# A change to a kernel

A Trainium2 kernel in Tile. Each change is traced through the code before it is run; then its result is given, and at the end why.

## The inputs

From the reference program:

~~~python
D_MODEL = 1024
BATCH = 1
SEQ = 1024
DEPTH = 1
FOX_HEADS = 8
FOX_HEAD_DIM = 64
FOX_WIDTH = FOX_HEADS * FOX_HEAD_DIM
RET_HEADS = 4
RET_HEAD_DIM = 128
RET_WIDTH = RET_HEADS * RET_HEAD_DIM
MIX_WIDTH = FOX_WIDTH + RET_WIDTH
D_FF = 4 * D_MODEL
Q_BLOCK = 128
RET_CHUNK = 128
ROPE_BASE = 10000.0
EPS = 1e-6
N_MOD = 6
IN_COLS = 4 * FOX_WIDTH + FOX_HEADS + 4 * RET_WIDTH
kernel_name = "hybrid_fox_retention_adaln_block"
_drawn_inputs = setup_inputs
def setup_inputs(seed: int = 0) -> dict:
    key = jax.random.key(seed)
    ks = jax.random.split(key, 16)
    nrm = jax.random.normal
    f32 = jnp.float32
    return {
        "x": nrm(ks[0], (BATCH, SEQ, D_MODEL), f32),
        "c": nrm(ks[1], (BATCH, D_MODEL), f32),
        "w_ada": nrm(ks[2], (DEPTH, D_MODEL, N_MOD * D_MODEL), f32) * (0.5 * D_MODEL ** -0.5),
        "b_ada": nrm(ks[3], (DEPTH, N_MOD * D_MODEL), f32) * 0.02,
        "w_in": nrm(ks[4], (DEPTH, D_MODEL, IN_COLS), f32) * D_MODEL ** -0.5,
        "b_forget": 2.0 + 0.5 * nrm(ks[5], (DEPTH, FOX_HEADS), f32),
        "q_norm_gain": 1.0 + 0.05 * nrm(ks[6], (DEPTH, FOX_HEAD_DIM), f32),
        "k_norm_gain": 1.0 + 0.05 * nrm(ks[7], (DEPTH, FOX_HEAD_DIM), f32),
        "fox_out_gain": 1.0 + 0.05 * nrm(ks[8], (DEPTH, FOX_HEADS, FOX_HEAD_DIM), f32),
        "ret_out_gain": 1.0 + 0.05 * nrm(ks[9], (DEPTH, RET_HEADS, RET_HEAD_DIM), f32),
        "w_out": nrm(ks[10], (DEPTH, MIX_WIDTH, D_MODEL), f32) * MIX_WIDTH ** -0.5,
        "w_mlp_in": nrm(ks[11], (DEPTH, D_MODEL, D_FF), f32) * D_MODEL ** -0.5,
        "w_mlp_out": nrm(ks[12], (DEPTH, D_FF, D_MODEL), f32) * D_FF ** -0.5,
    }
def setup_inputs(seed=0):
    import zlib
    import numpy as np
    out = dict(_drawn_inputs(seed))
    spreads = {}
    factors = {'b_forget': 2.821,
     'q_norm_gain': 8.0,
     'k_norm_gain': 8.0,
     'fox_out_gain': 8.0,
     'ret_out_gain': 8.0}
    for name, (base, spread) in spreads.items():
        noise = np.random.default_rng([zlib.crc32(name.encode()), seed]).standard_normal(out[name].shape)
        drawn = base * np.exp(spread * noise) if base else spread * noise
        out[name] = __import__('jax').numpy.asarray(drawn.astype(out[name].dtype))
    for name, factor in factors.items():
        out[name] = (out[name] * factor).astype(out[name].dtype)
    return out
~~~

## The kernel

This version passes the check below. Parts that the changes do not touch are left out, as marked.

~~~python
import math
from contextlib import ExitStack
import numpy as np
import concourse.bass as bass
import concourse.tile as tile
from concourse import mybir
from concourse.masks import make_identity
from concourse._compat import with_exitstack
F32 = mybir.dt.float32
F32R = mybir.dt.float32r
AF = mybir.ActivationFunctionType
ALU = mybir.AluOpType
AX = mybir.AxisListType
PSUM = bass.MemoryType.PSUM
DRAM = bass.MemoryType.DRAM
P = 128
S = 1024
D = 1024
NT = S // P
NK = D // P
FH, FD = 8, 64
RH, RD = 4, 128
FW = FH * FD
RW = RH * RD
DFF = 4 * D
EPS = 1e-6
OFF_FL = 4 * FW
OFF_R = OFF_FL + FH
CH = 512
NEG = -3.0e38
GAMMA = [1.0 - 2.0 ** (-5.0 - h) for h in range(RH)]
def _log1p_coefs(deg=10):
    k = np.arange(200)
    node = 0.5 + 0.5 * np.cos(np.pi * (k + 0.5) / 200)
    p = np.polynomial.chebyshev.Chebyshev.fit(node, np.log1p(node) / node, deg, domain=[0, 1])
    return [float(v) for v in p.convert(kind=np.polynomial.Polynomial).coef]
# ... lines 37 to 56 left out
):
    nc = tc.nc
    V, A, G, T, Q = nc.vector, nc.scalar, nc.gpsimd, nc.tensor, nc.sync
    cp = ctx.enter_context(tc.tile_pool(name="cp", bufs=1))
    wp = ctx.enter_context(tc.tile_pool(name="wp", bufs=1))
    dp = ctx.enter_context(tc.tile_pool(name="dp", bufs=1, space=DRAM))
    def tagged(tag, bufs):
        def make(shape, name, dt=F32):
            return wp.tile(shape, dt, tag=tag, name=name, bufs=bufs)
        return make
    s8 = tagged("s8", 18)
    mr = tagged("mr", 2)
    f4 = tagged("f4", 5)
    raw = tagged("raw", 2)
    ra = tagged("ra", 1)
    t2 = tagged("t2", 3)
    r2 = tagged("r2", 4)
    def f32(ap):
        return ap.bitcast(F32)
    ident = cp.tile([P, P], F32, name="ident")
    make_identity(nc, ident)
    tri = cp.tile([P, P], F32, name="tri")
    G.memset(tri, 1.0)
    G.affine_select(out=tri, in_=tri, compare_op=ALU.is_ge, fill=0.0, base=0, pattern=[[1, P]], channel_multiplier=-1)
    sm = cp.tile([P, 210], F32, name="sm")
    used = [0]
    def cols(n):
        used[0] += n
        return sm[:, used[0] - n : used[0]]
# ... lines 86 to 94 left out
    def mod(m, k):
        return mcol[:, 8 * m + k : 8 * m + k + 1]
    rows_d = dp.tile([2, D], F32, name="rows_d")
    z_d = dp.tile([FH, S], F32, name="z_d")
    lf_d = dp.tile([FH, S], F32, name="lf_d")
    nc_d = dp.tile([FH, S], F32, name="nc_d")
    gf_d = dp.tile([S, FW], F32, name="gf_d")
    mixr_d = dp.tile([NT // 2, P, 4 * CH], F32, name="mixr_d")
    x2_d = [dp.tile([P, 2 * D], F32, name=f"x2_d{n}") for n in range(4)]
    u_d = [[dp.tile([P, 4 * CH], F32, name=f"u_d{q}{n}") for n in range(4)] for q in range(4)]
    wd_d = [[dp.tile([P, 4 * CH], F32, name=f"wd_d{q}{n}") for n in range(4)] for q in range(4)]
    def rsqrt_(ap, n):
        G.tensor_tensor(ap, ap, mhalf.to_broadcast([P, n]), op=ALU.pow)
    def split_w(raw_ap, h_ap, l_ap, eng=V):
        A.copy(h_ap, raw_ap)
        eng.tensor_tensor(l_ap, raw_ap, f32(h_ap), op=ALU.subtract)
    px = ctx.enter_context(tc.tile_pool(name="px", bufs=1, space=PSUM))
    pT = ctx.enter_context(tc.tile_pool(name="pT", bufs=2, space=PSUM))
    pA = ctx.enter_context(tc.tile_pool(name="pA", bufs=1, space=PSUM))
    p1 = ExitStack()
    pb = p1.enter_context(tc.tile_pool(name="pb", bufs=4, space=PSUM))
    def xbank(name):
        return px.tile([P, CH], F32, tag="x", name=name)
    def bank(name):
        return pb.tile([P, CH], F32, tag="b", name=name)
    def tbank(name):
        return pT.tile([P, CH], F32, tag="T", name=name)
    def abank(name):
        return pA.tile([P, CH], F32, tag="A", name=name)
    turn = [tbank, tbank, abank]
    def rbank(name):
        turn.append(turn.pop(0))
        return turn[-1](name)
# ... lines 128 to 132 left out
    def load_ada_m(k):
        ada_m[k] = s8([P, 8, 2, P], f"wam{k}")
        for m in range(2):
            Q.dma_start(ada_m[k][:, :, m, :], wada_v[:, :, m * D + k * P : m * D + (k + 1) * P])
# ... lines 137 to 139 left out
    def load_x(g):
        xg[g] = s8([P, 2, D], f"x{g}")
        for i in range(2):
            Q.dma_start(xg[g][:, i, :], x_v[g][:, i, :])
    def load_first_w():
        wr = raw([P, 2, CH], "wr_first")
        Q.dma_start(wr, win_v[:, 0:2, OFF_R + 3 * RW : OFF_R + 4 * RW])
        early.append(wr)
# ... lines 148 to 155 left out
    V.tensor_tensor(c_act, c_act, c_sb, op=ALU.mult)
# ... lines 157 to 161 left out
    def ada_sum(w):
        for j in range(2):
            V.tensor_scalar(w[:, j], w[:, j], c_act[:, j : j + 1], None, op0=ALU.mult)
        for j in range(2, 8):
            a = w[:, j % 2]
            V.scalar_tensor_tensor(a, w[:, j], c_act[:, j : j + 1], a, op0=ALU.mult, op1=ALU.add)
    def ada_cols(w, ms, k, n):
        ps = xbank(f"mps{ms[0]}_{k}")
        for i, m in enumerate(ms):
            for j in range(n):
                T.matmul(ps[:, i : i + 1], w[:, j, i, :], ones, start=(j == 0), stop=(j == n - 1))
        for i, m in enumerate(ms):
            V.tensor_tensor(mod(m, k), ps[:, i : i + 1], bT[:, 8 * m + k : 8 * m + k + 1], op=ALU.add)
    def ada_stages(m, k, n):
        w = (mr if n > 1 else ra)([P, 8, n * P], f"wa{m}_{k}")
        def load():
            at = m * D + k * P
            tc.keep_in_program_order(A.dma_start(w, wada_v[:, :, at : at + n * P]))
        def sums():
            tc.keep_in_program_order(V.tensor_scalar(w[:, 0], w[:, 0], c_act[:, 0:1], None, op0=ALU.mult))
            for j in range(1, 8):
                V.scalar_tensor_tensor(w[:, 0], w[:, j], c_act[:, j : j + 1], w[:, 0], op0=ALU.mult, op1=ALU.add)
        def cols_():
            ps = xbank(f"mps{m}_{k}")
            for i in range(n):
                T.matmul(ps[:, i : i + 1], w[:, 0, i * P : (i + 1) * P], ones, start=True, stop=True)
            at = slice(8 * m + k, 8 * m + k + n)
            V.tensor_tensor(mcol[:, at], ps[:, 0:n], bT[:, at], op=ALU.add)
        return load, sums, cols_
    def norm_x(t):
        xt = xg[t // 2][:, t % 2, :]
        rr = r_x[:, t : t + 1]
        A.activation(ra([P, D], f"xsq{t}"), xt, AF.Square, accum_out=rr)
        V.tensor_scalar(rr, rr, 1.0 / D, EPS, op0=ALU.mult, op1=ALU.add)
        rsqrt_(rr, 1)
        V.tensor_scalar(xt, xt, rr, None, op0=ALU.mult)
# ... lines 198 to 208 left out
        for dst in (h32, ht[:, 0, hs]):
            A.activation(dst, tp, AF.Identity, bias=mod(0, k), scale=mod(1, k))
        V.tensor_tensor(ht[:, 1, hs], h32, f32(ht[:, 0, hs]), op=ALU.subtract)
    def load_win(k, col, name):
        wr = raw([P, 2, CH], f"wr_{name}_{k}")
        Q.dma_start(wr, win_v[:, k : k + 2, col : col + CH])
        return wr
    def proj_group(name, col, half, evac, hook=None, banks=None):
        toks = range(4 * half, 4 * half + 4)
        ps, wr = {}, None
# ... lines 219 to 233 left out
        for t in toks:
            evac(t, ps[t])
    def proj_block(name, col, evac, hook=None):
        for half in range(2):
            proj_group(name, col, half, evac, hook)
    def copy_out(t, dst, src):
        if t % 2 == 0:
            A.copy(dst, src)
        else:
            V.tensor_copy(dst, src)
    nat = {}
    def nat_tile(name, t):
        if (name, t // 4) not in nat:
            nat[name, t // 4] = s8([P, 4, CH], f"{name}{t // 4}")
        return nat[name, t // 4][:, t % 4, :]
    fox = {}
    def fox_tile(name, n):
        if (name, n) not in fox:
            fox[name, n] = s8([P, 2, NT, P], f"{name}{n}")
        return fox[name, n]
    def fox_pair_of(name, pr):
        return fox[name, pr // 2][:, pr % 2]
# ... lines 256 to 275 left out
    def evac_rope(name):
# ... lines 277 to 295 left out
        return go
    def pinned(dst, src):
        tc.keep_in_program_order(Q.dma_start(dst, src))
    def load_gain(g):
        t = f4([P, CH], f"gain_{g.tensor.name}")
        Q.dma_start(t, g.partition_broadcast(P))
        return t
    def evac_rg(t, ps):
        d = nat_tile("gr", t)
        A.activation(d, ps, AF.Sigmoid)
        V.tensor_tensor(d, ps, d, op=ALU.mult)
        G.tensor_tensor(d, d, tabs["ret"], op=ALU.mult)
    def evac_og(t, ps):
        sg = t2([P, CH], f"sgf{t}")
        A.activation(sg, ps, AF.Sigmoid)
        G.tensor_tensor(sg, sg, tabs["fox"], op=ALU.mult)
        Q.dma_start(gf_d[t * P : (t + 1) * P, :], sg)
# ... lines 313 to 331 left out
    def log_gates():
        W = S // 16
# ... lines 334 to 337 left out
        V.tensor_scalar(zz, zz, 0.0, None, op0=ALU.min)
        G.tensor_tensor(e, e_base.to_broadcast([P, W]), u, op=ALU.pow)
# ... lines 340 to 344 left out
        G.tensor_tensor(p_, p_, e, op=ALU.mult)
        G.tensor_tensor(p_, zz, p_, op=ALU.subtract)
        Q.dma_start(lf_d.rearrange("h (a w) -> (h a) w", w=W), p_)
    def forget_cumsum():
        cc = s8([P, 2, S], "cc")
        Q.dma_start(cc[:FH, 0, :], lf_d)
        V.tensor_tensor_scan(
            cc[:FH, 1, :], ones[:FH, :].to_broadcast([FH, S]), cc[:FH, 0, :], 0.0, op0=ALU.mult, op1=ALU.subtract
        )
        Q.dma_start(nc_d, cc[:FH, 1, :])
    mix_ret = {}
    def retention():
        st = None
# ... lines 358 to 427 left out
    todo = [[] for _ in range(41 + 5 * 11 + 7)]
    def plan(at, n, d_sum, d_col):
        m, k = cols_left[0]
        del cols_left[:n]
        stages = []
        def begin():
            stages.extend(ada_stages(m, k, n))
            stages[0]()
        todo[at].append(begin)
        todo[at + d_sum].append(lambda: stages[1]())
        todo[at + d_col].insert(0, lambda: stages[2]())
# ... lines 439 to 444 left out
    def ada_hook(k):
        for step in todo.pop(0) if todo else ():
            step()
    def ret_hook(n):
        def go(k):
            ada_hook(k)
            for _ in range(n):
                next(ret, None)
        return go
    def ahead(stage):
        def go(k):
            if k == 0:
                stage(0)
            if k + 1 < NK:
                stage(k + 1)
        return go
    def first_stage(k):
        if k + 4 < NK:
            load_ada_m(k + 4)
        if k in (4, 5):
            load_x(k - 2)
        if k == 6:
            tabs["ret"] = load_gain(ret_gain)
        ada_sum(ada_m[k])
        V.tensor_tensor(ada_m[k][:, 0], ada_m[k][:, 0], ada_m[k][:, 1], op=ALU.add)
        ada_cols(ada_m[k], [0, 1], k, 1)
        make_hT(k, 0)
# ... lines 472 to 474 left out
    for t in range(4, NT):
        norm_x(t)
    proj_group("rg", OFF_R + 3 * RW, 1, evac_rg, ahead(lambda k: make_hT(k, 1)))
    pinned(rc, rconst)
    for r in range(2):
# ... lines 480 to 491 left out
    def evac_rv(t, ps):
        copy_out(t, nat_tile("rv", t), ps)
# ... lines 494 to 501 left out
    ROWS = ((lo, hi), (hi, lo))
    mix_fox = [None] * 4
    nm2 = [r_x, c_sb]
    den2 = [cols(16) for _ in range(2)]
# ... lines 506 to 508 left out
    def prep_pair(pr):
        klt, kt, qt, wh = (s8([P, 2, S], f"{name}{pr}", dt) for name, dt in (("kl", F32R), ("kt", F32R), ("qt", F32R), ("wh", F32)))
        split = {}
        def part(name, half):
            if half:
                if name == "fk":
                    split[name] = ra([P, S], f"{name}H{pr}", F32R), klt[:, 0, :]
                else:
                    split[name] = wh[:, 1, :].bitcast(F32R), wh[:, 0, :].bitcast(F32R)
            hd, rest = split[name]
            tp = (xbank if pr else rbank)(f"{name}p{pr}{half}")
            for i in range(4):
                T.transpose(tp[:, i * P : (i + 1) * P], fox_pair_of(name, pr)[:, half * 4 + i, :], ident)
            hs = slice(half * CH, (half + 1) * CH)
            if name == "fk":
                A.copy(hd[:, hs], tp)
                V.tensor_tensor(rest[:, hs], tp, f32(hd[:, hs]), op=ALU.subtract)
            else:
                A.activation(hd[:, hs], tp, AF.Identity, scale=qkg)
                V.scalar_tensor_tensor(rest[:, hs], tp, qkg, f32(hd[:, hs]), op0=ALU.mult, op1=ALU.subtract)
            if half:
                return
            if name == "fk":
                for on, n, src, of in (
                    (hi, 1, klt, hi), (lo, 1, klt, hi), (lo, 0, hd, lo), (hi, 0, hd, lo), (hi, 0, klt, lo), (lo, 1, hd, hi), (hi, 1, hd, hi)
                ):
                    Q.dma_start(f32((kt if src is hd else klt)[on, n, :]), f32(hd[of, :] if src is hd else klt[of, 0, :]))
                return
            for n, (own, oth) in enumerate(ROWS):
                Q.dma_start(f32(qt[own, n, :]), f32(hd[own, :]))
                Q.dma_start(f32(qt[oth, n, :]), f32(rest[own, :]))
            for n in range(2):
                Q.dma_start(wh[:, n, :], nc_d[2 * pr + n, :].partition_broadcast(P))
        return (klt, kt, qt, wh), [lambda name=name, half=half: part(name, half) for name in ("fk", "fq") for half in (1, 0)]
    proj_group("fv", 2 * FW, 0, evac_fox("fv"), ret_hook(1))
    while todo:
        ada_hook(0)
    for n, m in enumerate((2, 5)):
        gp = rbank(f"gp{m}")
        T.transpose(gp[:8, :P], mcol[:, 8 * m : 8 * m + 8], ident)
        gs = t2([8, P], f"gs{m}")
        V.tensor_copy(gs, gp[:8, :P])
        Q.dma_start(rows_d[n, :].rearrange("(k p) -> k p", p=P), gs)
    for _ in ret:
# ... lines 553 to 558 left out
    pS = p2.enter_context(tc.tile_pool(name="pS", bufs=2, space=PSUM))
    pV = p2.enter_context(tc.tile_pool(name="pV", bufs=2, space=PSUM))
    turn2 = [tbank, lambda name: pV.tile([P, CH], F32, tag="V", name=name)]
    def score_units(pr, i, ops, den, ps):
        klt, kt, qt, wh = ops
        W = (i + 1) * P
        dg = slice(i * P, W)
        mcs = [(nm2[n][:, i : i + 1], ma2[n][:, i % 4 : i % 4 + 1]) for n in range(2)]
        def unit(c0):
            if c0 == 0:
                for n in range(2):
                    G.affine_select(
                        out=wh[:, n, dg], in_=wh[:, n, dg], compare_op=ALU.is_ge, fill=NEG, base=0, pattern=[[-1, P]], channel_multiplier=1
                    )
            c_ = slice(c0, min(c0 + CH, W))
            sp = [pS.tile([P, CH], F32, tag="S", name=f"S{pr}{n}{i}{c0}")[:, : c_.stop - c0] for n in range(2)]
            for n in range(2):
                T.matmul(sp[n], qt[:, n, dg], kt[:, n, c_], start=True, stop=False)
                T.matmul(sp[n], qt[:, n, dg], klt[:, n, c_], start=False, stop=True)
            for n in range(2):
                V.tensor_tensor_reduce(
                    ps[n][:, c_], sp[n], wh[:, n, c_], -1.0, 3.4e38, op0=ALU.add, op1=ALU.min, accum_out=mcs[n][c0 // CH]
                )
            if c_.stop < W:
                return
            for n in range(2):
# ... lines 585 to 587 left out
            def exps():
                for n in range(2):
                    A.activation(
                        ps[n][:, :W], ps[n][:, :W], AF.Exp, bias=mcs[n][0], scale=-1.0,
                        accum_out=den[:, 2 * i + n : 2 * i + n + 1],
                    )
            return exps
        return [lambda c0=c0: unit(c0) for c0 in range(0, W, CH)]
    def value_unit(pr, gg, ps, av, j2):
        js = (j2, j2 + 1)
        pts = {}
        def turned():
            for j in js:
                i0 = max(j - 2 * gg, 0)
                tp = turn2[j2 // 2 % 2](f"pt{pr}{gg}{j}").rearrange("p (n q) -> p n q", n=2)
                for n in range(2):
                    for i in range(i0, 2):
                        T.transpose(tp[:, n, i * P : (i + 1) * P], ps[i][n][:, j * P : (j + 1) * P], ident)
                pts[j] = r2([P, 2, 2 * P], f"pT{pr}{gg}{j}")
                (V.tensor_copy if j % 2 else A.copy)(pts[j][:, :, i0 * P :], tp[:, :, i0 * P :])
        def times():
            for j in js:
                i0 = max(j - 2 * gg, 0)
                at = slice(gg % 2 * 2 * P + i0 * P, (gg % 2 + 1) * 2 * P)
                for n, (own, _) in enumerate(ROWS):
                    T.matmul(
                        av[own, at],
                        fox_pair_of("fv", pr)[:, j, n * FD : (n + 1) * FD],
                        pts[j][:, n, i0 * P :],
                        start=(j == 0),
                        stop=(j == 2 * gg + 1),
                    )
        return turned, times
    def load_gate(pr):
        gt2[pr] = (raw if pr < 3 else ra)([P, NT, P], f"gt{pr}")
        Q.dma_start(gt2[pr], gf_d[:, pr * P : (pr + 1) * P].rearrange("(t p) d -> p t d", p=P))
    def finish_half(pr, g, av, den):
        gt = gt2[pr][:, 4 * g : 4 * g + 4, :]
        at = t2([P, CH], f"avT{pr}{g}")
        A.copy(at, av)
        o = t2([P, CH], f"o{pr}{g}")
        ov = o.rearrange("p (a d) -> p a d", d=FD)
        rr = rr2[g]
        dn = den[:, 8 * g : 8 * g + 8]
        V.scalar_tensor_tensor(dn, dn, EPS, dn, op0=ALU.mult, op1=ALU.mult)
        box = []
        def rows():
            nb = xbank(f"nb{pr}{g}")
            for i in range(4):
                T.transpose(nb[:, i * P : (i + 1) * P], at[:, i * P : (i + 1) * P], ident)
            box.append(nb)
            A.activation(o, nb, AF.Square)
            V.tensor_reduce(rr, ov, axis=AX.X, op=ALU.add)
            V.scalar_tensor_tensor(rr, rr, 1.0 / FD, dn, op0=ALU.mult, op1=ALU.add)
            rsqrt_(rr, 8)
        def norm():
            V.tensor_tensor(
                ov, box[0].rearrange("p (a d) -> p a d", d=FD), rr.unsqueeze(2).to_broadcast([P, 8, FD]), op=ALU.mult
            )
            G.tensor_tensor(o, o, gt.rearrange("p t d -> p (t d)"), op=ALU.mult)
        def turned():
            if mix_fox[pr] is None:
                mix_fox[pr] = s8([P, 2, S], f"mixf{pr}", F32R)
            mx = mix_fox[pr]
            tp = xbank(f"mtp{pr}{g}")
            for i in range(4):
                T.transpose(tp[:, i * P : (i + 1) * P], o[:, i * P : (i + 1) * P], ident)
            hs = slice(g * CH, (g + 1) * CH)
            A.copy(mx[:, 0, hs], tp)
            V.tensor_tensor(mx[:, 1, hs], tp, f32(mx[:, 0, hs]), op=ALU.subtract)
        return [rows, norm, None, turned]
    def reload_ret(g, make):
        mix_ret[g] = make([P, 2, 2, CH], f"mixr_{g}", F32R)
        Q.dma_start(f32(mix_ret[g].rearrange("p c m e -> p (c m e)")), mixr_d[g])
    def numerators(pr, gg):
        name = f"p{pr}{gg}"
        if gg == 3:
            two = [mr([P, 2, S], f"{name}{i}") for i in range(2)]
        elif gg == 2:
            return [[f4([P, S], f"{name}{i}{n}") for n in range(2)] for i in range(2)]
        elif gg == 1:
            t = s8([P, 2, 2, CH], name)
            two = [t[:, i] for i in range(2)]
        else:
            t = f4([P, 2, 2, 2 * P], name)
            two = [t[:, i] for i in range(2)]
        return [[two[i][:, n, :] for n in range(2)] for i in range(2)]
    ps0 = numerators(0, 3)
    first = [u for i in (1, 0) for u in score_units(0, 6 + i, ops, den2[0], ps0[i])]
    def first_scores(k):
        if k in (1, 2, 4, 5):
            exps = first.pop(0)()
            if exps:
                exps()
    proj_group("fv", 2 * FW, 1, evac_fox("fv"), first_scores, banks=[xbank, tbank, tbank, abank])
    LAG = 3
    x2, later = [], []
    ready, done = {(0, 3): 0}, set()
    p_of, av_of = {(0, 3): ps0}, {}
    steps = [(pr, gg) for pr in range(4) for gg in (3, 2, 1, 0)]
    ahead_s, ahead_v = steps[1:], list(steps)
    scores, values, waiting = [], [], None
    rnd = 0
    def open_step(pr, gg):
# ... lines 692 to 694 left out
        if pr and gg == 2:
            load_gate(pr)
        if pr < 3 and gg == (2 if pr == 0 else 3):
            nxt, parts = prep_pair(pr + 1)
            later.extend(parts[:2] + [None] + parts[2:])
        if (pr, gg) == (3, 2):
            reload_ret(0, s8)
            reload_ret(1, s8)
            for n in range(4):
                x2.append(s8([P, 2, D], f"x2_{n}"))
                Q.dma_start(x2[n], x_v[n])
        ps = p_of[pr, gg] = numerators(pr, gg)
        return [u for i in (1, 0) for u in score_units(pr, 2 * gg + i, ops, den2[pr % 2], ps[i])]
    def open_values(pr, gg):
        if gg % 2:
            av_of[pr, gg // 2] = abank(f"av{pr}{gg // 2}")
        return [(pr, gg, value_unit(pr, gg, p_of[pr, gg], av_of[pr, gg // 2], 2 * u), u == gg) for u in range(gg + 1)]
    nxt = exps = None
    ENG = mybir.EngineType
    load_gate(0)
    with tc.manual_schedule(engines={ENG.PE, ENG.Activation, ENG.DVE, ENG.Pool}):
        while ahead_s or scores or ahead_v or values or waiting or exps:
            if not values and ahead_v and ready.get(ahead_v[0], 1 << 30) <= rnd:
                values = open_values(*ahead_v.pop(0))
            if not scores and ahead_s:
                pr, gg = ahead_s[0]
                if pr == 0 or (pr - 1, gg) in done:
                    at_s = ahead_s.pop(0)
                    scores = open_step(*at_s)
            new = values.pop(0) if values else None
            if new:
                new[2][0]()
# ... lines 727 to 750 left out
    pb3 = p3.enter_context(tc.tile_pool(name="pb3", bufs=4, space=PSUM))
    turn3 = [lambda name: pb3.tile([P, CH], F32, tag="b3", name=name)] * 4 + [abank, xbank]
    def bank3(name):
        turn3.append(turn3.pop(0))
        return turn3[-1](name)
    gm = f4([P, D], "gm")
    Q.dma_start(gm, rows_d[0, :].partition_broadcast(P))
    wout_v = w_out.rearrange("(k p) e -> p k e", p=P)
    def x2_tok(t):
        return x2[t // 2][:, t % 2, :]
    def out_group(name, rows, nk, hf, toks, lhs, gate, hook=None):
        ps = {}
        wr = None
        cs_ = slice(hf * CH, (hf + 1) * CH)
        for kk in range(nk):
            if hook:
                hook(kk)
            if kk % 2 == 0:
                wr = raw([P, 2, CH], f"wr_{name}_{kk}")
                Q.dma_start(wr, rows(kk, cs_))
            w = wr[:, kk % 2, :]
            ws = f4([P, 2, CH], f"ws_{name}_{kk}", F32R)
            split_w(w, ws[:, 0, :], ws[:, 1, :])
            for n, t in enumerate(toks):
                if kk == 0:
                    ps[t] = bank3(f"po_{name}_{t}")
# ... lines 777 to 780 left out
        for t in toks:
            xs = x2_tok(t)[:, cs_]
            tmp = t2([P, CH], f"ga{name}{t}")
            V.tensor_tensor(tmp, ps[t], gate[:, cs_], op=ALU.mult)
            G.tensor_tensor(xs, tmp, xs, op=ALU.add)
    def mix_lhs(kk, t):
        if kk < 4:
            m = mix_ret[t // 2][:, t % 2]
            return m[:, 0, kk * P : (kk + 1) * P], m[:, 1, kk * P : (kk + 1) * P]
        m = mix_fox[kk - 4]
        return m[:, 0, t * P : (t + 1) * P], m[:, 1, t * P : (t + 1) * P]
    def wout_rows(kk, cs_):
        k = (kk + 4) % 8
        return wout_v[:, k : k + 2, cs_]
    h2r, h2 = {}, {}
    def h2_norm(t):
        xt = x2_tok(t)
        rr = r_x[:, t : t + 1]
        A.activation(ra([P, D], f"x2sq{t}"), xt, AF.Square, accum_out=rr)
        V.tensor_scalar(rr, rr, 1.0 / D, EPS, op0=ALU.mult, op1=ALU.add)
        rsqrt_(rr, 1)
        xn = [t2([P, CH], f"xn{t}{n}") for n in range(2)] if t < 5 else None
        if xn is None:
            v = s8([P, D], f"xn{t}")
            V.tensor_scalar(v, xt, rr, None, op0=ALU.mult)
            xn = [v[:, n * CH : (n + 1) * CH] for n in range(2)]
        else:
            for n in range(2):
                V.tensor_scalar(xn[n], xt[:, n * CH : (n + 1) * CH], rr, None, op0=ALU.mult)
        Q.dma_start(x2_d[t // 2][:, t % 2 * D : (t % 2 + 1) * D], xt)
        return xn
    def h2_turn(t, xn):
        half, cs_ = t // 4, slice(t % 4 * P, (t % 4 + 1) * P)
        for kq in range(2):
            tp = tbank(f"h2p{t}{kq}")
            for k in range(4):
                T.transpose(tp[:, k * P : (k + 1) * P], xn[kq][:, k * P : (k + 1) * P], ident)
            for k in range(4):
                dst, src_ = raw_of(f"r{half + 1}{kq + 1}")[:, k, cs_], tp[:, k * P : (k + 1) * P]
                sc, sh = mod(4, 4 * kq + k), mod(3, 4 * kq + k)
                if kq == 0:
                    A.activation(dst, src_, AF.Identity, bias=sh, scale=sc)
                else:
                    V.tensor_scalar(dst, src_, sc, sh, op0=ALU.mult, op1=ALU.add)
    def split_part(name, r, cs_):
        v = h2r[r][:, :, cs_]
        hh, hl = (part_of(name, part)[:, :, cs_] for part in range(2))
        A.copy(hh, v)
        V.tensor_tensor(hl, v, f32(hh), op=ALU.subtract)
    def make_h2(t):
        h2_turn(t, h2_norm(t))
        if t < 4:
            for kq in range(2):
                split_part(f"A1{kq + 1}", f"r1{kq + 1}", slice(t * P, (t + 1) * P))
        else:
            make_s2(t)
    def make_s2(t):
        cs_ = slice(t % 4 * P, (t % 4 + 1) * P)
        r21, r22, r11 = (h2r[r][:, :, cs_] for r in ("r21", "r22", "r11"))
        V.tensor_tensor(r21, r22, r21, op=ALU.add)
        V.tensor_tensor(r11, r21, r11, op=ALU.subtract)
        split_part("S2", "r11", cs_)
    def raw_of(name):
        if name not in h2r:
            h2r[name] = s8([P, 4, CH], f"h2{name}")
        return h2r[name]
    def part_of(name, part):
        if (name, part) not in h2:
            h2[name, part] = s8([P, 4, CH], f"h2{name}{part}", F32R)
        return h2[name, part]
    allt = list(range(NT))
    LO, HI = allt[:5], allt[5:]
    def finish_hook(kk):
        if last:
            last.pop(0)()
    def h2_hook(kk):
        if kk < 5:
            make_h2(kk)
    out_group("woA0", wout_rows, NK, 0, LO, mix_lhs, gm, finish_hook)
    out_group("woA1", wout_rows, NK, 1, LO, mix_lhs, gm)
    out_group("woB0", wout_rows, NK, 0, HI, mix_lhs, gm, h2_hook)
    out_group("woB1", wout_rows, NK, 1, HI, mix_lhs, gm)
    upper = [xbank, abank, tbank, tbank]
    lower = [lambda name: pb3.tile([P, CH], F32, tag="b3", name=name)] * 4
    wup_v = w_up.rearrange("(k p) e -> p k e", p=P)
    wdn_v = w_down.rearrange("(k p) e -> p k e", p=P)
    NE = 8
    W2 = 2 * P
    class Eighth:
        def __init__(self, e):
            self.e = e
            self.make = (lower if e % 2 == 0 else upper)
            self.b, self.split, self.c12 = {}, {}, None
        def load(self, names):
            for name, make in (("11", raw), ("21", f4), ("12", f4), ("22", f4)):
                if name in names:
                    r, c_ = int(name[0]) - 1, int(name[1]) - 1
                    if self.e == 1 and name == "22":
                        both = s8([P, 2, 4, W2], "wu1_22")
                        self.b["2"], w = both[:, 0], both[:, 1]
                    else:
                        w = make([P, 4, W2], f"wu{self.e}_{name}")
                    self.b[name] = w
                    at = self.e * CH + c_ * W2
                    Q.dma_start(w, wup_v[:, 4 * r : 4 * r + 4, at : at + W2])
        def halve(self, name):
            s = self.split[name] = mr([P, 2, 4, W2], f"wu{self.e}s{name}", F32R)
            split_w(self.b[name], s[:, 0], s[:, 1])
        def product(self, left, name, banks, first):
            if name not in self.split:
                self.halve(name)
            s = self.split.pop(name)
            for f in range(2):
                for k in range(4):
                    for m, (pw, ph) in enumerate(((0, 0), (0, 1), (1, 0))):
                        T.matmul(
                            banks[f],
                            s[:, pw, k, f * P : (f + 1) * P],
                            h2[left, ph][:, k, :],
                            start=(first and k == 0 and m == 0),
                            stop=(k == 3 and m == 2),
                            skip_group_check=not first,
                        )
        def square(self, st, f):
            if self.e < 2 and st is not self.c12:
                A.activation(st[:, f], st[:, f], AF.Relu)
                A.activation(st[:, f], st[:, f], AF.Square)
            else:
                V.scalar_tensor_tensor(st[:, f], st[:, f], 0.0, st[:, f], op0=ALU.max, op1=ALU.mult)
        def put(self, n, st):
            at = self.e % 2 * 2 * CH
            Q.dma_start(u_d[self.e // 2][n][:, at : at + 2 * CH], st.rearrange("p f c -> p (f c)"))
        def one(self):
            self.X = [self.make[f](f"X{self.e}_{f}") for f in range(2)]
            self.product("A11", "11", self.X, True)
            self.ua = s8([P, 2, 2, CH], f"ua{self.e}")
            self.c11, self.c22 = self.ua[:, 0], self.ua[:, 1]
            for f in range(2):
                A.copy(self.c11[:, f], self.X[f])
        def two(self):
            Y = [self.make[2 + f](f"Y{self.e}_{f}") for f in range(2)]
            self.product("A12", "21", Y, True)
            if self.e > 1:
                self.tees()
            for f in range(2):
                V.tensor_tensor(self.c11[:, f], Y[f], self.c11[:, f], op=ALU.add)
                self.square(self.c11, f)
            self.put(0, self.c11)
        def tees(self):
            b = self.b
            V.tensor_tensor(b["12"], b["12"], b["11"], op=ALU.subtract)
            if self.e != 1:
                b["2"] = ra([P, 4, W2], f"wt{self.e}")
            V.tensor_tensor(b["2"], b["22"], b["12"], op=ALU.subtract)
        def six(self):
            self.product("S2", "2", self.X, False)
            self.ub = s8([P, 2, 2, CH], f"ub{self.e}")
            self.c12, self.c21 = self.ub[:, 0], self.ub[:, 1]
            for f in range(2):
                A.copy(self.c12[:, f], self.X[f])
            b = self.b
            V.tensor_tensor(b["11"], b["2"], b["11"], op=ALU.subtract)
            V.tensor_tensor(b["21"], b["21"], b["2"], op=ALU.subtract)
        def five(self):
            self.Z = [self.make[2 + f](f"Z{self.e}_{f}") for f in range(2)]
            self.product("S1", "12", self.Z, True)
            for f in range(2):
                A.copy(self.c22[:, f], self.Z[f])
        def seven(self):
            self.product("S3", "11", self.X, False)
            for f in range(2):
                V.tensor_tensor(self.c22[:, f], self.X[f], self.c22[:, f], op=ALU.add)
                self.square(self.c22, f)
            self.put(3, self.c22)
        def three(self):
            self.product("S4", "22", self.Z, False)
            for f in range(2):
                V.tensor_tensor(self.c12[:, f], self.Z[f], self.c12[:, f], op=ALU.add)
                self.square(self.c12, f)
            self.put(1, self.c12)
        def four(self):
            self.product("A22", "21", self.X, False)
            for f in range(2):
                A.activation(self.c21[:, f], self.X[f], AF.Relu)
                V.scalar_tensor_tensor(self.c21[:, f], self.X[f], 0.0, self.c21[:, f], op0=ALU.max, op1=ALU.mult)
                V.tensor_tensor(self.c21[:, f], self.c21[:, f], self.c22[:, f], op=ALU.add)
            self.put(2, self.c21)
    gf, wg = [], []
    def gate_load(n):
        if not gf:
            for hf in range(2):
                gf.append(r2([P, CH], f"gf{hf}"))
                Q.dma_start(gf[hf], rows_d[1, hf * CH : (hf + 1) * CH].partition_broadcast(P))
            wg.append(s8([P, 2, 2, CH], "wg"))
        tc.keep_in_program_order(Q.dma_start(wg[0][:, n % 2].rearrange("p h c -> p (h c)"), wdn_v[:, n, :]))
    def gate_times(n):
        w = wg[0][:, n % 2]
        for hf in range(2):
            G.tensor_tensor(w[:, hf], w[:, hf], gf[hf], op=ALU.mult)
        if n % 4 < 2:
            G.tensor_tensor(w[:, 1], w[:, 1], w[:, 0], op=ALU.subtract)
    def gate_store(n):
        e, c_, f = n // 4, n // 2 % 2, n % 2
        at = (e % 2 * 2 + f) * CH
        for hf in range(2):
            tc.keep_in_program_order(Q.dma_start(wd_d[e // 2][2 * c_ + hf][:, at : at + CH], wg[0][:, n % 2, hf]))
    eighths = [Eighth(e) for e in range(NE)]
    e0, e1 = eighths[:2]
    whole = slice(0, CH)
    steps = [lambda e=e, n=n: getattr(eighths[e], n)() for n in ("six", "five", "seven", "three", "four") for e in range(2)]
    for e in range(2, NE):
        steps += [lambda e=e, n=n: getattr(eighths[e], n)() for n in ("one", "two", "six", "five", "seven", "three", "four")]
    side = [[] for _ in range(len(steps) + 4)]
    for n in range(32):
        at = 2 + n // 2 * 3 + n % 2
        for d, what in ((0, gate_load), (1, gate_times), (2, gate_store)):
            side[at + d].append(lambda what=what, n=n: what(n))
    for e in range(2, NE):
        at = 4 if e == 2 else 10 + 7 * (e - 3)
        side[at].append(lambda e=e: eighths[e].load(("11", "21", "12")))
        at = 7 if e == 2 else 10 + 7 * (e - 3) + 4
        side[at].append(lambda e=e: eighths[e].load(("22",)))
    e0.load(("11", "21"))
    e0.halve("11")
    e0.halve("21")
    e1.load(("11", "21"))
    xn = {t: h2_norm(t) for t in HI}
    ENG = mybir.EngineType
    for e in (e0, e1):
        e.load(("12", "22"))
    with tc.manual_schedule(engines={ENG.PE, ENG.Activation, ENG.DVE}):
        for n, t in enumerate(HI):
            if n == 0:
                e0.one()
            elif n == 1:
                e0.two()
            else:
                e1.one()
            h2_turn(t, xn[t])
            make_s2(t)
            if n == 0:
                e0.tees()
        e1.two()
    e1.tees()
    split_part("S1", "r21", whole)
    split_part("A22", "r22", whole)
    r22, r12, r11 = (h2r[r] for r in ("r22", "r12", "r11"))
    V.tensor_tensor(r22, r22, r11, op=ALU.subtract)
    split_part("S3", "r22", whole)
    V.tensor_tensor(r12, r12, r11, op=ALU.subtract)
    split_part("S4", "r12", whole)
    for n, step in enumerate(steps):
        step()
        for what in side[n]:
            what()
    for what in sum(side[len(steps) :], []):
        what()
    x2b = []
    for q in range(4):
        blk = {}
        def load(name):
            d, n = {"a11": (u_d, 0), "a12": (u_d, 1), "s1": (u_d, 2), "a22": (u_d, 3),
                    "b11": (wd_d, 0), "t1": (wd_d, 1), "b21": (wd_d, 2), "b22": (wd_d, 3)}[name]
            blk[name] = s8([P, 4, CH], f"{name}_{q}")
            Q.dma_start(blk[name].rearrange("p f c -> p (f c)"), d[q][n])
        def add(banks, half, hf, end=False):
            cs_ = slice(hf * CH, (hf + 1) * CH)
            for i in range(4):
                t = 4 * half + i
                xs = x2b[t // 2][:, t % 2, cs_]
                V.tensor_tensor(xs, banks[i], xs, op=ALU.add)
                if end and q == 3:
                    Q.dma_start(out[t * P : (t + 1) * P, cs_], xs)
        def product(n, av, bv, banks, first, odd):
            sa = [s8([P, 4, CH], f"sa{q}{n}{part}", F32R) for part in range(2)]
            split_w(av, sa[0], sa[1])
            if odd:
                sb = [[f4([P, 2, CH], f"sb{q}{n}{part}{g}", F32R) for g in range(2)] for part in range(2)]
                for g in range(2):
                    split_w(bv(g), sb[0][g], sb[1][g])
            else:
                sb = [mr([P, 4, CH], f"sb{q}{n}{part}", F32R) for part in range(2)]
                for g in range(2):
                    gg_ = slice(2 * g, 2 * g + 2)
                    split_w(bv(g), sb[0][:, gg_], sb[1][:, gg_])
                sb = [[s[:, 0:2], s[:, 2:4]] for s in sb]
            for i in range(4):
                ii = slice(i * P, (i + 1) * P)
                for a in range(4):
                    for m, (pa, pb_) in enumerate(((0, 0), (0, 1), (1, 0))):
                        T.matmul(
                            banks[i],
                            sa[pa][:, a, ii],
                            sb[pb_][a // 2][:, a % 2, :],
                            start=(first and a == 0 and m == 0),
                            stop=(a == 3 and m == 2),
                            skip_group_check=not first,
                        )
        def two(name):
            return lambda g: blk[name][:, 2 * g : 2 * g + 2]
        for name in ("a11", "b11", "a12", "b21"):
            load(name)
        X = [lower[i](f"V{q}_{i}") for i in range(4)]
        product(1, blk["a11"], two("b11"), X, True, 0)
        if q == 0:
            for n in range(4):
                x2b.append(s8([P, 2, D], f"x2b{n}"))
                Q.dma_start(x2b[n].rearrange("p i d -> p (i d)"), x2_d[n])
        for name in ("s1", "t1", "b22"):
            load(name)
        add(X, 0, 0)
        V.tensor_tensor(blk["a11"], blk["s1"], blk["a11"], op=ALU.subtract)
        t_two = [raw([P, 2, CH], f"wdt{q}{g}") for g in range(2)]
        for g in range(2):
            G.tensor_tensor(t_two[g], two("b22")(g), two("t1")(g), op=ALU.subtract)
        Y = [upper[i](f"W{q}_{i}") for i in range(4)]
        product(2, blk["a12"], two("b21"), Y, True, 1)
        add(Y, 0, 0, True)
        for g in range(2):
            G.tensor_tensor(two("b11")(g), t_two[g], two("b11")(g), op=ALU.subtract)
            G.tensor_tensor(two("b21")(g), two("b21")(g), t_two[g], op=ALU.subtract)
        load("a22")
        product(6, blk["a11"], lambda g: t_two[g], X, False, 0)
        add(X, 0, 1)
        V.tensor_tensor(blk["a12"], blk["a12"], blk["a11"], op=ALU.subtract)
        Y = [upper[i](f"U{q}_{i}") for i in range(4)]
        product(5, blk["s1"], two("t1"), Y, True, 1)
        add(Y, 1, 1)
        V.tensor_tensor(blk["s1"], blk["a22"], blk["a11"], op=ALU.subtract)
        product(7, blk["s1"], two("b11"), X, False, 0)
        add(X, 1, 1, True)
        product(3, blk["a12"], two("b22"), Y, False, 1)
        add(Y, 0, 1, True)
        product(4, blk["a22"], two("b21"), X, False, 0)
        add(X, 1, 0, True)
    p3.close()
_INS = [
    "x", "c", "w_ada", "b_ada", "w_in", "b_forget", "q_norm_gain", "k_norm_gain",
    "fox_out_gain", "ret_out_gain", "w_out", "w_mlp_in", "w_mlp_out",
]
def _shape_constants():
    pos = np.arange(S, dtype=np.float32)
    inv = np.power(np.float32(10000.0), -np.arange(0, RD, 2, dtype=np.float32) / np.float32(RD)).astype(np.float32)
    ang = (pos[:, None] * inv[None, :]).astype(np.float32).astype(np.float64)
    rope = np.concatenate([np.cos(ang), np.sin(ang)], axis=1).astype(np.float32)
    n = np.arange(P, dtype=np.float64)[:, None]
    gam = np.array(GAMMA)[None, :]
    rconst = np.concatenate([RD**-0.5 * gam ** -(n + 1.0), EPS * gam ** (-2.0 * (n + 1.0)), gam**P + 0 * n], axis=1).astype(np.float32)
    return rope, rconst
def kernel(**inputs):
# ... lines 1131 to 1135 left out
    def add(name, a):
        a = np.ascontiguousarray(a)
        arrays[f"in_{name}_dram"] = a
        args.append(nc.dram_tensor(f"in_{name}_dram", a.shape, mybir.dt.from_np(a.dtype), kind="ExternalInput").ap())
# ... lines 1140 to 1147 left out
    args.append(nc.dram_tensor("out_0_dram", (S, D), F32, kind="ExternalOutput").ap())
    with _tile.TileContext(nc, schedule_with_timeline_sim=True) as tc:
        tile_block(tc, *args)
    r = _run(nc, [arrays], core_ids=[0])
    return r.results[0]["out_0_dram"].reshape(1, S, D)
~~~

## The check

Each version is built for the chip and then run in the instruction-level simulator with its race detector on. The run must end, and the outputs must be finite and agree with the reference within bounds. A version can fail by a data race, a semaphore race, a deadlock, NaN or inf, wrong values, a read of memory that it has not written, or a refusal by the build. The simulator fills memory that was never written with NaN and refuses most reads of bytes that still belong to an earlier tile. Tile gives a tile its slot at its first write; tiles of one tag take their slots in the order in which the code first writes them, while other ready work may be reordered; a deadlock over slots is found when the kernel is built.

## Change 1, to the kernel above

~~~diff
--- before.py
+++ after.py
@@ -799,7 +799,7 @@
         A.activation(ra([P, D], f"x2sq{t}"), xt, AF.Square, accum_out=rr)
         V.tensor_scalar(rr, rr, 1.0 / D, EPS, op0=ALU.mult, op1=ALU.add)
         rsqrt_(rr, 1)
-        xn = [t2([P, CH], f"xn{t}{n}") for n in range(2)] if t < 5 else None
+        xn = [r2([P, CH], f"xn{t}{n}") for n in range(2)] if t < 5 else None
         if xn is None:
             v = s8([P, D], f"xn{t}")
             V.tensor_scalar(v, xt, rr, None, op0=ALU.mult)
@@ -866,6 +866,7 @@
     wdn_v = w_down.rearrange("(k p) e -> p k e", p=P)
     NE = 8
     W2 = 2 * P
+    stores = []
     class Eighth:
         def __init__(self, e):
             self.e = e
@@ -909,7 +910,7 @@
                 V.scalar_tensor_tensor(st[:, f], st[:, f], 0.0, st[:, f], op0=ALU.max, op1=ALU.mult)
         def put(self, n, st):
             at = self.e % 2 * 2 * CH
-            Q.dma_start(u_d[self.e // 2][n][:, at : at + 2 * CH], st.rearrange("p f c -> p (f c)"))
+            stores.append(lambda: Q.dma_start(u_d[self.e // 2][n][:, at : at + 2 * CH], st.rearrange("p f c -> p (f c)")))
         def one(self):
             self.X = [self.make[f](f"X{self.e}_{f}") for f in range(2)]
             self.product("A11", "11", self.X, True)
@@ -920,10 +921,13 @@
         def two(self):
             Y = [self.make[2 + f](f"Y{self.e}_{f}") for f in range(2)]
             self.product("A12", "21", Y, True)
+            self.Y = Y
             if self.e > 1:
                 self.tees()
+                self.end_two()
+        def end_two(self):
             for f in range(2):
-                V.tensor_tensor(self.c11[:, f], Y[f], self.c11[:, f], op=ALU.add)
+                V.tensor_tensor(self.c11[:, f], self.Y[f], self.c11[:, f], op=ALU.add)
                 self.square(self.c11, f)
             self.put(0, self.c11)
         def tees(self):
@@ -972,7 +976,7 @@
                 gf.append(r2([P, CH], f"gf{hf}"))
                 Q.dma_start(gf[hf], rows_d[1, hf * CH : (hf + 1) * CH].partition_broadcast(P))
             wg.append(s8([P, 2, 2, CH], "wg"))
-        tc.keep_in_program_order(Q.dma_start(wg[0][:, n % 2].rearrange("p h c -> p (h c)"), wdn_v[:, n, :]))
+        Q.dma_start(wg[0][:, n % 2].rearrange("p h c -> p (h c)"), wdn_v[:, n, :])
     def gate_times(n):
         w = wg[0][:, n % 2]
         for hf in range(2):
@@ -983,7 +987,7 @@
         e, c_, f = n // 4, n // 2 % 2, n % 2
         at = (e % 2 * 2 + f) * CH
         for hf in range(2):
-            tc.keep_in_program_order(Q.dma_start(wd_d[e // 2][2 * c_ + hf][:, at : at + CH], wg[0][:, n % 2, hf]))
+            Q.dma_start(wd_d[e // 2][2 * c_ + hf][:, at : at + CH], wg[0][:, n % 2, hf])
     eighths = [Eighth(e) for e in range(NE)]
     e0, e1 = eighths[:2]
     whole = slice(0, CH)
@@ -1009,32 +1013,39 @@
     for e in (e0, e1):
         e.load(("12", "22"))
     with tc.manual_schedule(engines={ENG.PE, ENG.Activation, ENG.DVE}):
-        for n, t in enumerate(HI):
-            if n == 0:
-                e0.one()
-            elif n == 1:
-                e0.two()
-            else:
-                e1.one()
-            h2_turn(t, xn[t])
-            make_s2(t)
-            if n == 0:
-                e0.tees()
+        e0.one()
+        h2_turn(HI[0], xn[HI[0]])
+        make_s2(HI[0])
+        e0.tees()
+        e1.halve("11")
+        e0.two()
+        h2_turn(HI[1], xn[HI[1]])
+        make_s2(HI[1])
+        e1.halve("21")
+        e1.one()
+        h2_turn(HI[2], xn[HI[2]])
+        make_s2(HI[2])
         e1.two()
+        e0.halve("2")
     e1.tees()
+    e0.end_two()
     split_part("S1", "r21", whole)
+    e1.end_two()
     split_part("A22", "r22", whole)
     r22, r12, r11 = (h2r[r] for r in ("r22", "r12", "r11"))
     V.tensor_tensor(r22, r22, r11, op=ALU.subtract)
     split_part("S3", "r22", whole)
     V.tensor_tensor(r12, r12, r11, op=ALU.subtract)
     split_part("S4", "r12", whole)
-    for n, step in enumerate(steps):
-        step()
-        for what in side[n]:
+    with tc.manual_schedule(engines={ENG.SP}):
+        for n, step in enumerate(steps):
+            due = list(stores)
+            stores.clear()
+            step()
+            for what in side[n] + due:
+                what()
+        for what in sum(side[len(steps) :], []) + stores:
             what()
-    for what in sum(side[len(steps) :], []):
-        what()
     x2b = []
     for q in range(4):
         blk = {}
@@ -1078,21 +1089,22 @@
                         )
         def two(name):
             return lambda g: blk[name][:, 2 * g : 2 * g + 2]
-        for name in ("a11", "b11", "a12", "b21"):
+        for name in ("a11", "b11", "t1", "b22", "a12", "b21"):
             load(name)
+        def load_x2(n):
+            x2b.append(s8([P, 2, D], f"x2b{n}"))
+            Q.dma_start(x2b[n].rearrange("p i d -> p (i d)"), x2_d[n])
+        t_two = [raw([P, 2, CH], f"wdt{q}{g}") for g in range(2)]
+        for g in range(2):
+            G.tensor_tensor(t_two[g], two("b22")(g), two("t1")(g), op=ALU.subtract)
         X = [lower[i](f"V{q}_{i}") for i in range(4)]
         product(1, blk["a11"], two("b11"), X, True, 0)
         if q == 0:
-            for n in range(4):
-                x2b.append(s8([P, 2, D], f"x2b{n}"))
-                Q.dma_start(x2b[n].rearrange("p i d -> p (i d)"), x2_d[n])
-        for name in ("s1", "t1", "b22"):
-            load(name)
+            load_x2(0)
+            load_x2(1)
+        load("s1")
         add(X, 0, 0)
         V.tensor_tensor(blk["a11"], blk["s1"], blk["a11"], op=ALU.subtract)
-        t_two = [raw([P, 2, CH], f"wdt{q}{g}") for g in range(2)]
-        for g in range(2):
-            G.tensor_tensor(t_two[g], two("b22")(g), two("t1")(g), op=ALU.subtract)
         Y = [upper[i](f"W{q}_{i}") for i in range(4)]
         product(2, blk["a12"], two("b21"), Y, True, 1)
         add(Y, 0, 0, True)
@@ -1100,6 +1112,9 @@
             G.tensor_tensor(two("b11")(g), t_two[g], two("b11")(g), op=ALU.subtract)
             G.tensor_tensor(two("b21")(g), two("b21")(g), t_two[g], op=ALU.subtract)
         load("a22")
+        if q == 0:
+            load_x2(2)
+            load_x2(3)
         product(6, blk["a11"], lambda g: t_two[g], X, False, 0)
         add(X, 0, 1)
         V.tensor_tensor(blk["a12"], blk["a12"], blk["a11"], op=ALU.subtract)
~~~

### Trace

1. The diff in order.
 - `h2_norm`: `xn` for t < 5 moves from tag `t2` (3 slots) to `r2` (4 slots).
 - `put`: the `u_d` store becomes a lambda in a list `stores`.
 - `two`: `Y` kept as `self.Y`. The add, square and put go to `end_two`, called at once only for e > 1.
 - `gate_load`, `gate_store`: `keep_in_program_order` dropped.
 - Before the steps: order of `halve`, `one`, `two` rewritten in the manual block (`mr`, b3, `tbank`). `e0.halve("2")` added, both `end_two` calls after it.
 - Steps loop: inside a manual schedule of SP, each store one step late.
 - Down loop: `t1`, `b22` and `t_two` (`raw`) earlier, `x2b` loads split 2 and 2 (`s8`).

2. Tag `r2`. An `r2` tile was `[P, 2, 2 * P]`, 512 fp32, and `[P, CH]` is also 512, so no size grows. Five trips of `h2_hook` take two slots each: t=0 slots 0,1; t=1 slots 2,3; t=2 reuses 0,1 after `h2_turn(0)` transposed them. The later `gf` tiles take two after t=4. `V.tensor_scalar` writes each half before `T.transpose` reads it.

3. Does the deferred lambda see the wrong tile? It closes over `self`, `n`, `at` and `st` of one call of `put`, and each call has its own frame. The loop does `due = list(stores)`, clears, runs `step()`, then side work and `due`. At n=0 `due` holds the two c11 stores. Step 4 (`seven` of e0) puts c22, stored after step 5. The last put, `four` of e7 at step 51, is still in `stores` when the closing sum is built. All 32 stores are issued, once each.

4. Is `st` changed or released before its late store? After `put(0)` nothing writes c11. c22 after `put(3)` is only read by `four`. c12 and c21 have no later writer. The store is an accessor of `ua` or `ub`, so the release waits for it, and the following `ua` first written in code, e2 at step 10, comes after c21 of e0 is stored at step 9.

5. `mr`, two slots. `e0.halve("11")` and `e0.halve("21")` fill both. `e1.halve("11")` follows `e0.one`, whose matmuls free the first. `e1.halve("21")` follows `e0.two`, which frees the second. `e0.halve("2")` follows `e1.one`, which freed e1's 11. `e1.six` halves its "2" into the slot of e1's 21, freed by `e1.two`. On ACT each waiting copy stands behind matmuls that PE reaches earlier in its own manual order. No circle forms.

6. Names. `product` tests `if name not in self.split`, so `e1.one`, `e1.two` and `e0.six` find their halves and pop them. `e0.tees()` sets `b["2"]` before `e0.halve("2")`. `b["22"]` was loaded before the block.

7. Do PSUM banks outlive their turn? e0 holds X and Y in the four b3 banks, Y until `e0.end_two`. The next b3 tile is Z at step 2. e1's Y takes both `tbank` slots at `e1.two`, after the last `h2_turn`. Nothing between there and `e1.end_two` asks for a `tbank`. `self.c12` is None in `end_two`, so `square` takes the ACT branch as before. c11 was written by `A.copy` in `one`.

8. Can the SP order circle? A load stuck at the head of SP would hold back stores behind it. `f4`: e2's 21 and 12 at side 4 take e0's 12 (last read in `five`, step 2) and e1's 12 (step 3); e2's 22 at side 7 takes e0's 22 (step 6). e3 at side 10 takes both 21s (steps 8, 9); its 22 at side 14 takes e2's 12 (step 13). `raw`: e2's 11 follows `seven` of e0 (step 4), e3's follows step 5. e4 at side 17 takes e2's 22 and 21 (steps 15, 16). Every load needs only steps already past.

9. The reverse need: `ua` of e2 at step 10 needs stores of e0, placed no later than 9. `ub` of e2 at step 12 needs at most the store at 10, behind e3's loads, which wait on steps up to 9. A middle trip, `ub` of e3 at step 19, can take `ua` of e2, read last at step 16 and stored by then.

10. `wg` loads at step 2. Counting `s8` there: 14 operand halves, two `ua`, two `ub` and `both` make 19, above 18, with `wg` 20. These tiles are all in the code before the change, in the same first-write order, so the diff adds none; the printed lines leave the excess unexplained. What the change could add is SP waiting at `wg` behind a store. The c11 stores stand before it, at n=0. `both` is released by `three` of e1 (step 7), which reads no later SP load: e2's first use is step 10. If `wg` takes that slot, SP resumes in time. This is the least certain place.

11. Gate order on SP: load 0 at side 2, store 0 at 4, load 2 at 5; load 1 at 3, store 1 at 5, load 3 at 6. Each reload of a half of `wg` follows its store, and Tile puts the waits of times and store. Dropping the pins removes no dependency.

12. Down loop. For q=0 six blocks, two `sa`, two `x2b`, then `s1` make 11 `s8` tiles; with `a22` and the other `x2b` the count stays under 18, since `sa` pairs turn over. For later q, 8 blocks, 4 `x2b` and two `sa` pairs are 16.

13. Is `x2b` read early? `add(X, 0, 0)` and `add(Y, 0, 0, True)` touch t 0..3, entries 0 and 1. Entries 2 and 3 load before product 6; the first read is `add(Y, 1, 1)`.

14. `t_two` moved up: `t1` and `b22` load first, and neither is written in between. Its `raw` slots were last used by product 6 and the b21 subtraction of the previous q, or by "11" of e6 and e7. Both operands are SBUF fp32, legal on Pool. `b11` is changed only after product 1 split it.

15. Weighing: no printed line shows a fault. The riskiest new access is the late `u_d` store on an ordered SP queue; it is closed by `due` running one step later, ahead of the slot reuse, and by loads that wait only on past steps. The `s8` count at `wg` leaves some risk of a deadlock. The forecast is a pass.

Verdict before the run: it passes the check (chance of passing: 77 in 100).

### Result

The version deadlocked.

~~~text
DeadlockException: Deadlock detected!
Tile wg_6653 (needed by I-6654, InstDMACopy from kernel.py::979) is waiting for a slot of tag 's8' of pool 'wp' (bufs=18); all of that tag's slots are held by h2A110_5919, h2A111_5920, h2A120_5923, h2A121_5924, h2A220_6539, h2A221_6540, h2S10_6529, h2S11_6530, h2S20_6106, h2S21_6107, h2S30_6544, h2S31_6545, h2S40_6549, h2S41_6550, ua0_6358, ua1_6466, ub0_6579, ub1_6613.
If the tiles on a line above must be live at the same time, raise bufs= for their tag or give some of them another tag.
  line 1164, in kernel: with _tile.TileContext(nc, schedule_with_timeline_sim=True) as tc:
~~~

## Trying a fix

The message has `wg` waiting for an `s8` slot: 14 operand halves, `ua0`, `ua1`, `ub0` and `ub1` hold all 18. `both` is absent: its last reader is the halving of "22" in e1's `three` (step 7), but its slot goes to `ub1`, first written at step 1, ahead of `wg` at side 2. So step 10 of the trace gives that slot to the wrong tile. The next to free is `ua0`, after `four` of e0 (step 8) and its two stores. The c22 store is put at step 4 and issued after step 5. Under `tc.manual_schedule(engines={ENG.SP})` it stands behind the `wg` load: a circle. One repair is to place the first gate load behind that store, yet before `ua2` (step 10). Shifting the gate sequence keeps SP's order and the late stores.

~~~diff
--- before.py
+++ after.py
@@ -997,5 +997,5 @@
     side = [[] for _ in range(len(steps) + 4)]
     for n in range(32):
-        at = 2 + n // 2 * 3 + n % 2
+        at = 6 + n // 2 * 3 + n % 2
         for d, what in ((0, gate_load), (1, gate_times), (2, gate_store)):
             side[at + d].append(lambda what=what, n=n: what(n))
~~~

The c22 store of e0 now precedes `wg`, which takes `ua0`'s slot after step 8; nothing up to step 8 needs a later SP transfer. Three slots then rotate: `ua2` can take `ua1`'s, `ub2` takes `ub0`'s, `ua3` takes `ub1`'s, each stored in time. The last gate store lands at side 54 of indices 0 to 55. A second fault in the down loop could still be hidden, but its counts stay under 18, so a pass is likelier. Chance of passing: 77 in 100.

The patched version passed the check.

The run confirms that gate work starting at side 6 removes the circle; the patched version was not run on a chip. It cures the fault for the check. "Yet before `ua2`" is stricter than shown: all stores of e0 and e1 are issued by the side work of step 10, so a first gate load soon after could also get a slot, though `side` would then need more entries, since a start above 7 puts the last gate store past index 55. The old start at side 2 gave no work on `wg` beside steps 2 to 5: `wg` had to wait for `ua0`'s slot, which `four` of e0 (step 8) frees. Another tag for `wg` is another place.

## Why change 1 failed

The rule comes from the section on the check: a first write waits for a slot, and first writes of one tag keep code order, so `ub1` goes ahead of the gate tile. No operand half can be released, since later eighths read them all.

Before the change the first gate load was pinned at the same side entry, but the `u_d` stores were not. They could go ahead of it and free `ua0`.

On a chip. The build stops while the instructions are being ordered, so no program exists and nothing reaches a chip.

The trace in hindsight. Step 10 reached the place and counted 19 and 20 correctly, then closed it with "If `wg` takes that slot, SP resumes in time." It never asked who is next in line. Its "What the change could add is SP waiting at `wg` behind a store" also had the danger reversed: the stores that matter wait behind `wg`.

"The diff adds none" is true of tiles, but the diff put the stores and `wg` on one ordered queue.

Step 8's "Every load needs only steps already past" covered the `wu` loads and left `wg` out. Steps 4 and 9 placed the stores "at step 9" or "no later than 9" without the blocked DMA in front of them. Step 15 therefore rested on a false closure.

The tag's 18 slots, the order of `steps` and `side`, and `due` show the circle before any run. The patched version changes the start of the gate entries and nothing else.

To carry over. When a change puts a queue in manual order, take each DMA there that first writes a tile, list the holders of its tag in first-write order, and check that no release it needs depends on a DMA later in that same queue.
